# Down-projection tail of the FFN: residual accumulated into the output by DMA, and a new step order and operand placement for the last chunk

A Trainium2 kernel in Tile, reviewed for correctness before it was run.

## The reference

~~~python
import math
import jax, jax.numpy as jnp
from jax import lax
import numpy as np
D_MODEL = 1024
BATCH = 1
SEQ = 1024
DEPTH = 1
MLA_HEADS = 8
MLA_Q_LORA = 256
MLA_KV_LORA = 128
MLA_NOPE_DIM = 64
MLA_ROPE_DIM = 32
MLA_V_DIM = 64
ROPE_THETA = 10000.0
Q_BLOCK = 128
SC_DIM = 256
SC_WIDTH = 3
SSD_HEADS = 4
SSD_HEAD_DIM = 64
SSD_GROUPS = 2
SSD_STATE = 128
SSD_CONV_WIDTH = 4
SSD_CHUNK = 128
FFN_DIM = 2816
FFN_CONV_WIDTH = 3
NORM_EPS = 1e-6
MLA_QK_DIM = MLA_NOPE_DIM + MLA_ROPE_DIM
MLA_OUT = MLA_HEADS * MLA_V_DIM
SSD_DIM = SSD_HEADS * SSD_HEAD_DIM
SSD_CONV_DIM = SSD_DIM + 2 * SSD_GROUPS * SSD_STATE
SSD_IN = SSD_DIM + SSD_CONV_DIM + SSD_HEADS
IN_WIDTHS = (MLA_Q_LORA, MLA_KV_LORA, MLA_ROPE_DIM, SC_DIM, SC_DIM, SC_DIM, SSD_IN)
IN_SPLITS = tuple(int(v) for v in np.cumsum(IN_WIDTHS)[:-1])
D_IN = sum(IN_WIDTHS)
D_MIX = MLA_OUT + SC_DIM + SSD_DIM
kernel_name = "hybrid_mla_shortconv_ssd_convffn"
def rms_norm(x, w):
    xf = x.astype(jnp.float32)
    y = xf * lax.rsqrt(jnp.mean(xf * xf, axis=-1, keepdims=True) + NORM_EPS)
    return (y * w.astype(jnp.float32)).astype(x.dtype)
def causal_dwconv(u, w):
    width = w.shape[0]
    s = u.shape[1]
    up = jnp.pad(u, ((0, 0), (width - 1, 0), (0, 0)))
    out = up[:, 0:s] * w[0]
    for i in range(1, width):
        out = out + up[:, i:i + s] * w[i]
    return out
def rope(x, cos, sin):
    x1, x2 = jnp.split(x, 2, axis=-1)
    return jnp.concatenate([x1 * cos - x2 * sin, x2 * cos + x1 * sin], axis=-1).astype(x.dtype)
def mla_mixer(c_q, c_kv, k_rope, cos, sin, q_norm, w_q_up, kv_norm, w_kv_up):
    b, s, _ = c_q.shape
    q = (rms_norm(c_q, q_norm) @ w_q_up).reshape(b, s, MLA_HEADS, MLA_QK_DIM)
    q_nope = q[..., :MLA_NOPE_DIM]
    q_rope = rope(q[..., MLA_NOPE_DIM:], cos[:, :, None, :], sin[:, :, None, :])
    kv = (rms_norm(c_kv, kv_norm) @ w_kv_up).reshape(b, s, MLA_HEADS, MLA_NOPE_DIM + MLA_V_DIM)
    k_nope = kv[..., :MLA_NOPE_DIM]
    v = kv[..., MLA_NOPE_DIM:]
    k_rope = rope(k_rope, cos, sin)
    scale = MLA_QK_DIM ** -0.5
    key_idx = jnp.arange(s)
    def block(i):
        start = i * Q_BLOCK
        qn = lax.dynamic_slice_in_dim(q_nope, start, Q_BLOCK, axis=1)
        qr = lax.dynamic_slice_in_dim(q_rope, start, Q_BLOCK, axis=1)
        sc = jnp.einsum("bqhd,bkhd->bhqk", qn, k_nope) + jnp.einsum("bqhd,bkd->bhqk", qr, k_rope)
        sc = sc.astype(jnp.float32) * scale
        causal = (start + jnp.arange(Q_BLOCK))[:, None] >= key_idx[None, :]
        p = jax.nn.softmax(jnp.where(causal, sc, -jnp.inf), axis=-1)
        return jnp.einsum("bhqk,bkhd->bqhd", p.astype(v.dtype), v)
    out = lax.map(block, jnp.arange(s // Q_BLOCK))
    return out.transpose(1, 0, 2, 3, 4).reshape(b, s, MLA_OUT)
def short_conv_mixer(gate_b, gate_c, h, conv_w):
    return gate_b * causal_dwconv(gate_c * h, conv_w)
def ssd_scan(xdt, a_dt, bh, ch):
    b, s, h, p = xdt.shape
    n = bh.shape[-1]
    L = SSD_CHUNK
    c = s // L
    xdt = xdt.reshape(b, c, L, h, p)
    bh = bh.reshape(b, c, L, h, n)
    ch = ch.reshape(b, c, L, h, n)
    a_cs = jnp.cumsum(a_dt.reshape(b, c, L, h).transpose(0, 3, 1, 2), axis=-1)
    diff = a_cs[..., :, None] - a_cs[..., None, :]
    tri = jnp.tril(jnp.ones((L, L), dtype=bool))
    decay_in = jnp.exp(jnp.where(tri, diff, -jnp.inf))
    scores = jnp.einsum("bclhn,bcshn->bhcls", ch, bh) * decay_in
    y_diag = jnp.einsum("bhcls,bcshp->bclhp", scores, xdt)
    decay_to_end = jnp.exp(a_cs[..., -1:] - a_cs).transpose(0, 2, 3, 1)
    chunk_states = jnp.einsum("bclhn,bclhp->bchpn", bh * decay_to_end[..., None], xdt)
    chunk_decay = jnp.exp(a_cs[..., -1]).transpose(2, 0, 1)
    def step(state, inp):
        st, dec = inp
        return state * dec[..., None, None] + st, state
    init = jnp.zeros((b, h, p, n), chunk_states.dtype)
    _, prev = lax.scan(step, init, (chunk_states.transpose(1, 0, 2, 3, 4), chunk_decay))
    prev = prev.transpose(1, 0, 2, 3, 4)
    decay_from_start = jnp.exp(a_cs).transpose(0, 2, 3, 1)
    y_off = jnp.einsum("bclhn,bchpn->bclhp", ch, prev) * decay_from_start[..., None]
    return (y_diag + y_off).reshape(b, s, h, p)
def ssd_mixer(zxbcdt, conv_w, conv_b, dt_bias, a_log, d_skip, norm_w):
    b, s, _ = zxbcdt.shape
    z = zxbcdt[..., :SSD_DIM]
    xbc = zxbcdt[..., SSD_DIM:SSD_DIM + SSD_CONV_DIM]
    dt = zxbcdt[..., SSD_DIM + SSD_CONV_DIM:]
    xbc = jax.nn.silu(causal_dwconv(xbc, conv_w) + conv_b)
    xs = xbc[..., :SSD_DIM].reshape(b, s, SSD_HEADS, SSD_HEAD_DIM)
    heads_per_group = SSD_HEADS // SSD_GROUPS
    gn = SSD_GROUPS * SSD_STATE
    bm = jnp.repeat(xbc[..., SSD_DIM:SSD_DIM + gn].reshape(b, s, SSD_GROUPS, SSD_STATE), heads_per_group, axis=2)
    cm = jnp.repeat(xbc[..., SSD_DIM + gn:].reshape(b, s, SSD_GROUPS, SSD_STATE), heads_per_group, axis=2)
    dt = jax.nn.softplus(dt.astype(jnp.float32) + dt_bias.astype(jnp.float32))
    a = -jnp.exp(a_log.astype(jnp.float32))
    y = ssd_scan(xs * dt[..., None], dt * a, bm, cm)
    y = y + xs * d_skip[:, None]
    y = y.reshape(b, s, SSD_DIM).astype(zxbcdt.dtype)
    return rms_norm(y * jax.nn.silu(z), norm_w)
def setup_inputs(seed: int = 0) -> dict:
    key = jax.random.key(seed)
    ks = jax.random.split(key, 24)
    L = DEPTH
    def normal(k, shape, scale):
        return scale * jax.random.normal(k, shape, jnp.float32)
    def gain(k, n):
        return 1.0 + normal(k, (L, n), 0.02)
    dt0 = jnp.exp(jax.random.uniform(ks[15], (L, SSD_HEADS), jnp.float32, math.log(1e-3), math.log(1e-1)))
    return {
        "x": normal(ks[0], (BATCH, SEQ, D_MODEL), 1.0),
        "positions": jnp.broadcast_to(jnp.arange(SEQ, dtype=jnp.int32), (BATCH, SEQ)),
        "norm_mix_pre": gain(ks[1], D_MODEL),
        "norm_mix_post": gain(ks[2], D_MODEL),
        "norm_ffn_pre": gain(ks[3], D_MODEL),
        "norm_ffn_post": gain(ks[4], D_MODEL),
        "w_in": normal(ks[5], (L, D_MODEL, D_IN), D_MODEL ** -0.5),
        "mla_q_norm": gain(ks[6], MLA_Q_LORA),
        "mla_w_q_up": normal(ks[7], (L, MLA_Q_LORA, MLA_HEADS * MLA_QK_DIM), MLA_Q_LORA ** -0.5),
        "mla_kv_norm": gain(ks[8], MLA_KV_LORA),
        "mla_w_kv_up": normal(ks[9], (L, MLA_KV_LORA, MLA_HEADS * (MLA_NOPE_DIM + MLA_V_DIM)), MLA_KV_LORA ** -0.5),
        "sc_conv_w": normal(ks[10], (L, SC_WIDTH, SC_DIM), SC_WIDTH ** -0.5),
        "ssd_conv_w": normal(ks[11], (L, SSD_CONV_WIDTH, SSD_CONV_DIM), SSD_CONV_WIDTH ** -0.5),
        "ssd_conv_b": normal(ks[12], (L, SSD_CONV_DIM), 0.02),
        "ssd_dt_bias": dt0 + jnp.log(-jnp.expm1(-dt0)),
        "ssd_a_log": jnp.log(jax.random.uniform(ks[13], (L, SSD_HEADS), jnp.float32, 1.0, 16.0)),
        "ssd_d": 1.0 + normal(ks[14], (L, SSD_HEADS), 0.1),
        "ssd_norm": gain(ks[16], SSD_DIM),
        "w_out": normal(ks[17], (L, D_MIX, D_MODEL), D_MIX ** -0.5),
        "ffn_w_up": normal(ks[18], (L, D_MODEL, 2 * FFN_DIM), D_MODEL ** -0.5),
        "ffn_conv_w": normal(ks[19], (L, FFN_CONV_WIDTH, 2 * FFN_DIM), FFN_CONV_WIDTH ** -0.5),
        "ffn_conv_b": normal(ks[20], (L, 2 * FFN_DIM), 0.02),
        "ffn_w_down": normal(ks[21], (L, FFN_DIM, D_MODEL), FFN_DIM ** -0.5),
    }
def reference(x, positions, norm_mix_pre, norm_mix_post, norm_ffn_pre, norm_ffn_post, w_in,
              mla_q_norm, mla_w_q_up, mla_kv_norm, mla_w_kv_up, sc_conv_w, ssd_conv_w, ssd_conv_b,
              ssd_dt_bias, ssd_a_log, ssd_d, ssd_norm, w_out, ffn_w_up, ffn_conv_w, ffn_conv_b,
              ffn_w_down):
    inv_freq = 1.0 / (ROPE_THETA ** (jnp.arange(0, MLA_ROPE_DIM, 2, dtype=jnp.float32) / MLA_ROPE_DIM))
    ang = positions.astype(jnp.float32)[..., None] * inv_freq
    cos = jnp.cos(ang).astype(x.dtype)
    sin = jnp.sin(ang).astype(x.dtype)
    for l in range(DEPTH):
        h = rms_norm(x, norm_mix_pre[l])
        c_q, c_kv, k_rope, sc_b, sc_c, sc_h, ssd_in = jnp.split(h @ w_in[l], IN_SPLITS, axis=-1)
        y_att = mla_mixer(c_q, c_kv, k_rope, cos, sin, mla_q_norm[l], mla_w_q_up[l], mla_kv_norm[l], mla_w_kv_up[l])
        y_conv = short_conv_mixer(sc_b, sc_c, sc_h, sc_conv_w[l])
        y_ssd = ssd_mixer(ssd_in, ssd_conv_w[l], ssd_conv_b[l], ssd_dt_bias[l], ssd_a_log[l], ssd_d[l], ssd_norm[l])
        mixed = jnp.concatenate([y_att, y_conv, y_ssd], axis=-1) @ w_out[l]
        x = x + rms_norm(mixed, norm_mix_post[l])
        h = rms_norm(x, norm_ffn_pre[l])
        u = causal_dwconv(h @ ffn_w_up[l], ffn_conv_w[l]) + ffn_conv_b[l]
        gate, up = jnp.split(u, 2, axis=-1)
        x = x + rms_norm((jax.nn.silu(gate) * up) @ ffn_w_down[l], norm_ffn_post[l])
    return x
_drawn_inputs = setup_inputs
def setup_inputs(seed=0):
    import zlib
    import numpy as np
    out = dict(_drawn_inputs(seed))
    spreads = {}
    factors = {'norm_mix_post': 3.37,
     'norm_ffn_pre': 3.591,
     'norm_ffn_post': 17.573,
     'mla_q_norm': 8.0,
     'mla_kv_norm': 8.0,
     'ssd_conv_b': 3.681,
     'ssd_dt_bias': 28.208,
     'ssd_norm': 26.84,
     'ffn_conv_b': 3.464,
     'ssd_a_log': 8.0}
    for name, (base, spread) in spreads.items():
        noise = np.random.default_rng([zlib.crc32(name.encode()), seed]).standard_normal(out[name].shape)
        drawn = base * np.exp(spread * noise) if base else spread * noise
        out[name] = __import__('jax').numpy.asarray(drawn.astype(out[name].dtype))
    for name, factor in factors.items():
        out[name] = (out[name] * factor).astype(out[name].dtype)
    return out
~~~

## The kernel before

This version passed the check below.

Parts that the change does not touch are left out, as marked.

~~~python
import math
from contextlib import ExitStack
import concourse.bass as bass
import concourse.tile as tile
from concourse import mybir
from concourse._compat import with_exitstack
F32 = mybir.dt.float32
F32R = mybir.dt.float32r
BF16 = mybir.dt.bfloat16
I32 = mybir.dt.int32
AF = mybir.ActivationFunctionType
ALU = mybir.AluOpType
PSUM = bass.MemoryType.PSUM
DRAM = bass.MemoryType.DRAM
D = 1024
T = 1024
H = 8
NOPE = 64
ROPE = 32
QK = NOPE + ROPE
VD = 64
FFN = 2816
EPS = 1e-6
SCALE = QK ** -0.5
NEG = -1e30
KD = D // 128
NT = T // 128
NJ = FFN // 128
NQ = 420
_COLS = {}
# ... lines 31 to 35 left out
NCP = _n
@with_exitstack
def trunk(ctx: ExitStack, tc: tile.TileContext, x, xt, pos, cp, cst, amask, gains, wqkv, win, wqn, wqr, wkn,
# ... lines 39 to 41 left out
    def newpool(stack, name, bufs=1, **kw):
        if kw.get("space") is not DRAM:
            kw.setdefault("reuse_waits", "tile")
        return stack.enter_context(tc.tile_pool(name=name, bufs=bufs, **kw))
# ... lines 46 to 49 left out
    cpt = const.tile([128, NCP], F32, name="cpt")
    ct = const.tile([128, 384], F32, name="ct")
    post = const.tile([128, NT], I32, name="post")
# ... lines 53 to 56 left out
    ones = const.tile([128, 2], F32, name="ones")
# ... lines 58 to 61 left out
    def load_raw(src, w=1024):
        if more and more[2] % 3 == 2:
            raw = more[0].tile([128, 1024], F32, name="xraw")
        else:
            raw = wst.tile([128, 1024], F32, name="raw", bufs=2)
# ... lines 67 to 71 left out
    def split_w(raw, w=1024, eng=None):
        if more and more[1] % 4 == 3:
            hi = more[0].tile([128, 1024], F32R, name="xhi")
            lo = more[0].tile([128, 1024], F32R, name="xlo")
        else:
            hi = wst.tile([128, 1024], F32R, name="whi", bufs=3)
            lo = wst.tile([128, 1024], F32R, name="wlo", bufs=3)
# ... lines 79 to 82 left out
        return hi, lo
    def load_w(src, w=1024):
        return split_w(load_raw(src, w), w)
    def mm3(ps, ah, al, bh, bl, start, stop):
# ... lines 87 to 89 left out
    def rsqrt(sp_, v, n, tag, bufs=2):
        y = sp_.tile([128, n], F32, name=tag + "_y", bufs=bufs)
        t = sp_.tile([128, n], F32, name=tag + "_t", bufs=bufs)
# ... lines 93 to 102 left out
    def rsqrt_act(sp_, v, n, tag, bufs=2):
        y = sp_.tile([128, n], F32, name=tag + "_y", bufs=bufs)
        t = sp_.tile([128, n], F32, name=tag + "_t", bufs=bufs)
# ... lines 106 to 115 left out
    for i in range(4, 8):
        y[i] = yA.tile([128, T], F32, name=f"y{i}")
    acts = ExitStack()
    keep = newpool(acts, "keep")
    qkvT = [keep.tile([128, 2, T], F32R, name="a8", bufs=3) for _ in range(3)]
# ... lines 121 to 123 left out
    def bank(tag="sk"):
        return psA.tile([128, 512], F32, name=tag)
    ah = newpool(a, "ah", side="right")
    hh = ah.tile([128, KD, T], F32R, name="hh")
    hl = ah.tile([128, KD, T], F32R, name="hl")
    al = newpool(a, "al")
    rB = al.tile([128, T], F32, name="rB")
    cq_ss = al.tile([128, 2 * NT], F32, name="cq_ss")
    x_ss = al.tile([128, NT], F32, name="x_ss")
    crs = ExitStack()
    crp = newpool(crs, "crp")
    craw = crp.tile([128, NT, NQ], F32, name="craw")
    rope_d = dram.tile([32, T], F32, name="rope_d")
    krope_d = dram.tile([32, 2, T], F32, name="krope_d")
    qrope_d = dram.tile([2, 128, 2, T], F32, name="qrope_d")
    def mean_square(t):
        xk = st1.tile([128, D], F32, name="xk", bufs=4)
        junk = st1.tile([128, D], BF16, name="junk", bufs=1)
        sp.dma_start(out=xk, in_=x[t * 128:(t + 1) * 128, :])
        act.activation(junk, xk, AF.Square, accum_out=x_ss[:, t:t + 1])
    def angles():
        pf = al.tile([128, NT], F32, name="pf")
        dve.tensor_copy(pf, post)
        ang = al.tile([128, NT, 16], F32, name="ang")
# ... lines 148 to 150 left out
        nn = al.tile([128, NT, 16], F32, name="nn")
# ... lines 152 to 160 left out
        sc = al.tile([128, NT, 32], F32, name="sc")
        hs = al.tile([128, NT, 16], F32, name="hs")
# ... lines 163 to 167 left out
    with ExitStack() as g0:
# ... lines 169 to 171 left out
        zero = st.tile([128, 420], F32R, name="zero", bufs=1)
# ... lines 173 to 175 left out
        for k in range(KD):
            wr = st.tile([128, NQ], F32, name="wr", bufs=2)
            wh = st.tile([128, NQ], F32R, name="wh", bufs=2)
            wl = st.tile([128, NQ], F32R, name="wl", bufs=2)
            xr = st.tile([128, T], F32, name="xr", bufs=2)
# ... lines 181 to 208 left out
    if True:
        ms = small.tile([128, NT], F32, name="ms")
        dve.tensor_scalar(out=ms, in0=x_ss, scalar1=1.0 / D, scalar2=EPS, op0=ALU.mult, op1=ALU.add)
        rx = rsqrt(small, ms, NT, "rs")
    def col_to_rows(col, n, stack_pool, dst, tag):
        pt = bank()
        pe.transpose(pt[0:n, 0:128], col, ident)
        sb = stack_pool.tile([n, 128], F32, name="c_sb")
        dr = dram.tile([n, 128], F32, name=tag + "_dr")
# ... lines 218 to 221 left out
    with ExitStack() as g2:
        st = newpool(g2, "st2")
        tb = st.tile([32, T], F32, name="tb")
# ... lines 225 to 230 left out
        jk = st.tile([128, 256], BF16, name="jk")
# ... lines 232 to 235 left out
        v2 = st.tile([128, 2, NT], F32, name="v2")
        r2 = st.tile([128, NT], F32, name="r2")
# ... lines 238 to 264 left out
        kr = st.tile([128, NT, 32], F32, name="kr")
        ko = st.tile([128, NT, 32], F32, name="ko")
        kt = st.tile([128, NT, 16], F32, name="kt")
# ... lines 268 to 274 left out
        ks = st.tile([32, 2, T], F32R, name="ks")
# ... lines 276 to 283 left out
        dtv = al.tile([128, NT, 4], F32, name="dtv")
# ... lines 285 to 289 left out
    xbc = [xp.tile([128, 2, T], F32, name=f"xbc{i}") for i in range(3)]
    marks = []
    def in_tile(src, after=None):
# ... lines 293 to 300 left out
        u = ut.tile([128, T], F32, name="u")
# ... lines 302 to 311 left out
    e = al.tile([128, 32], F32, name="e")
    s_ = al.tile([128, 32], F32, name="s_")
    s2 = al.tile([128, 32], F32, name="s2")
    po = al.tile([128, 32], F32, name="po")
# ... lines 316 to 327 left out
    av = al.tile([128, 4], F32, name="av")
    act.activation(av, par("alog", 0, 4), AF.Exp)
    adt = al.tile([128, NT, 4], F32, name="adt")
# ... lines 331 to 335 left out
    acs = al.tile([128, 32], F32, name="acs")
# ... lines 337 to 339 left out
    acr = al.tile([32, 128], F32, name="acr")
    dve.tensor_copy(acr, pa2[0:32, 0:128])
    acs_d = dram.tile([NT, 4, 128], F32, name="acs_d")
    sp.dma_start(out=acs_d.rearrange("c h l -> (c h) l"), in_=acr)
    for i in range(6):
        u = in_tile(win[i], last_sq if i == 2 else None)
        if i == 1:
            tc.add_manual_dep(first_tr.ins, marks[2].ins.name,
                              mybir.DependencyInfo(mybir.DependencyClass.NoSync, mybir.DependencyReason.DATA),
                              reason="the norms of c_q and c_kv take that long")
        acc = ut.tile([128, T], F32, name="acc", bufs=1)
# ... lines 351 to 356 left out
    with ExitStack() as g4:
        st = newpool(g4, "st4")
        tb = [st.tile([128, T], F32, name=f"tb{i}") for i in range(2)]
# ... lines 360 to 366 left out
        for hf in range(2):
# ... lines 368 to 373 left out
            for j in range(2):
                t1 = st.tile([128, 512], F32, name="t1", bufs=2)
                t2 = st.tile([128, 512], F32, name="t2", bufs=1)
                qr = st.tile([128, 2, 512], F32R, name="qr", bufs=2)
# ... lines 378 to 388 left out
    vs = sd.tile([128, NT], F32, name="vs")
    for c in range(NT):
        cs = slice(c * 128, (c + 1) * 128)
        aB = sd.tile([128, 4, 128], F32, name="aB", bufs=2)
        sp.dma_start(out=aB, in_=acs_d[c].rearrange("h l -> (h l)").partition_broadcast(128))
        eB = sd.tile([128, 4, 128], F32, name="eB")
        act.activation(eB, aB, AF.Exp)
        dg = sd.tile([128, 4, 128], F32, name="dg", bufs=2)
# ... lines 397 to 405 left out
        xd = sd.tile([128, 4, 64], F32, name="xd", bufs=2)
        dve.tensor_tensor(out=xd, in0=px[:, 0:256].rearrange("p (h q) -> p h q", h=4),
                          in1=dtv[:, c, :].unsqueeze(2).broadcast_to([128, 4, 64]), op=ALU.mult)
        if c < NT - 1:
            bt = sd.tile([128, 256], F32, name="bt")
            act.copy(bt, px[:, 256:512])
            xe = sd.tile([128, 4, 64], F32, name="xe")
# ... lines 413 to 416 left out
        M = dg
# ... lines 418 to 421 left out
        if c > 0:
            Cd = sd.tile([128, 4, 128], F32, name="Cd")
# ... lines 424 to 432 left out
        if c < NT - 1:
# ... lines 434 to 437 left out
            new = sd.tile([128, 4, 64], F32, name="prev", bufs=2)
# ... lines 439 to 449 left out
        sq = sd.tile([128, 2, 128], F32, name="sq")
# ... lines 451 to 456 left out
    col_to_rows(rs, NT, small, rB2 := sd.tile([128, T], F32, name="rB2"), "r2")
# ... lines 458 to 461 left out
    for i in range(2):
# ... lines 463 to 465 left out
        acc = ut.tile([128, T], F32, name="acc", bufs=1)
# ... lines 467 to 472 left out
    for i in range(4):
        y[i] = yB.tile([128, T], F32, name=f"y{i}")
    b = ExitStack()
    psb = newpool(b, "psb", bufs=2, space=PSUM)
    def sbank(tag):
        return psb.tile([128, 512], F32, name=tag, bufs={"po": 1, "pt": 3, "S": 4}[tag])
    vp = newpool(b, "vp")
    bk = newpool(b, "bk")
    Kt = [bk.tile([QK + 32 * i, 2, T], F32R, name=f"K{i}") for i in range(2)]
    Qt = [bk.tile([QK + 32 * i, 2, T], F32R, name=f"Q{i}") for i in range(2)]
# ... lines 483 to 485 left out
    mstrip = bk.tile([128, T], F32, name="mstrip")
# ... lines 487 to 489 left out
    pdz = [[bk.tile([128, 512], F32R, name=f"pd{i}{j}") for j in range(2)] for i in range(2)]
# ... lines 491 to 493 left out
    lsum = bk.tile([128, H, NT], F32, name="lsum")
    wvb = [bk.tile([128, 512], F32R, name=f"wv{i}") for i in range(2)]
# ... lines 496 to 515 left out
    stage = {}
    def first_rows(K, hf, src):
        ts = slice(hf * 512, (hf + 1) * 512)
        act.copy(K[0:64, 0, ts], src[0:64, :])
        return dve.tensor_tensor(out=K[0:64, 1, ts], in0=src[0:64, :], in1=K[0:64, 0, ts].bitcast(F32),
                                 op=ALU.subtract)
    def project(pr):
        cs = slice(pr * 128, (pr + 1) * 128)
        kst = wk_.tile([128, T], F32, name="kst")
        qst = wk_.tile([128, T], F32, name="qst")
# ... lines 526 to 549 left out
    def prepare(h):
# ... lines 551 to 553 left out
        K, Q = Kt[eo], Qt[eo]
# ... lines 555 to 563 left out
    def a8(own):
        return own.tile([128, 4, 512], F32R, name="a8", bufs=3 if own is keep else 11)
# ... lines 566 to 573 left out
    def scores(h, g):
        K, Q = Kt[h % 2], Qt[h % 2]
        P = []
        wide = g > 1
        m = wk_.tile([128, 2 + 2 * wide], F32, name=f"m{wide}", bufs=4)
        for jj in range(2):
            j = 2 * g + jj
            n = (j + 1) * 128
            qs = slice(j * 128, (j + 1) * 128)
            p = wk_.tile([128, T], F32, name="P", bufs=7)
            first = n if n <= 512 else min(512, n - 256)
            for c, (c0, e_) in enumerate(((0, first), (first, n - first))[:1 + wide]):
                S = sbank("S")
                w = max(256, e_)
                last_score[0] = mm3(S[:, 0:w], Q[:, 0, qs], Q[:, 1, qs], K[:, 0, c0:c0 + w], K[:, 1, c0:c0 + w], True, True)
                dve.tensor_tensor_reduce(out=p[:, c0:c0 + e_], in0=S[:, 0:e_],
                                         in1=mstrip[:, T - n + c0:T - n + c0 + e_], scale=-SCALE,
                                         scalar=m[:, jj:jj + 1] if c else 3e38,
                                         op0=ALU.add, op1=ALU.min, accum_out=m[:, 2 * c + jj:2 * c + jj + 1])
            P.append(p)
        m = m[:, 2:4] if wide else m
# ... lines 595 to 600 left out
    def transposed(P, g, kk):
        pt = sbank("pt")
        if kk == g:
# ... lines 604 to 606 left out
            for jj in range(2):
                pe.transpose(pt[:, 256 + jj * 128:384 + jj * 128], P[jj][:, 2 * g * 128:(2 * g + 1) * 128], ident)
            sl = slice(128, 512)
            parts = ((2 * g, 256), (2 * g + 1, 0))
        else:
            pth = wk_.tile([128, 512], F32R, name="pth", bufs=2)
            ptl = wk_.tile([128, 512], F32R, name="ptl", bufs=2)
            for kz in range(2):
                for jj in range(2):
                    kb = 2 * kk + kz
                    pe.transpose(pt[:, kz * 256 + jj * 128:kz * 256 + (jj + 1) * 128],
                                 P[jj][:, kb * 128:(kb + 1) * 128], ident)
            sl = slice(0, 512)
            parts = ((2 * kk, 0), (2 * kk + 1, 256))
        act.copy(pth[:, sl], pt[:, sl])
        dve.tensor_tensor(out=ptl[:, sl], in0=pt[:, sl], in1=pth[:, sl].bitcast(F32), op=ALU.subtract)
        return pth, ptl, parts
    def weighted(h, g, kk, V, pth, ptl, parts):
        last = orders[h == H - 1].index(g) % 2
        if not last and kk == 0:
            po[0] = sbank("po")
        o = po[0][:, (g % 2) * 256:(g % 2 + 1) * 256]
        for z, (kb, c0) in enumerate(parts):
            pe.matmul(o, V[:, kb, h % 4, :], pth[:, c0:c0 + 256], start=kk == 0 and z == 0, stop=False)
            pe.matmul(o, V[:, kb, h % 4, :], ptl[:, c0:c0 + 256], start=False, stop=kk == g and z == 1)
        if last and kk == g:
            pr, eo = divmod(h, 2)
            G = g // 2
            tmp = wk_.tile([64, 512], F32, name="tmp")
            act.copy(tmp, po[0][64:128, :])
            dve.tensor_tensor(out=y[pr][eo * 64:eo * 64 + 64, G * 512:(G + 1) * 512], in0=po[0][0:64, :], in1=tmp,
                              op=ALU.add)
            if eo and G == (h < H - 1):
                normalise(pr)
    def normalise(pr):
# ... lines 642 to 648 left out
        li = wk_.tile([128, 2 * NT], F32, name="li")
# ... lines 650 to 652 left out
        lr = wk_.tile([16, 128], F32, name="lr")
        dve.tensor_copy(lr, pt[0:16, 0:128])
        ld = dram.tile([2, T], F32, name="ld", bufs=2)
        rows_out[0] = sp.dma_start(out=ld.rearrange("a (j q) -> (a j) q", q=128), in_=lr)
        lB = wk_.tile([128, T], F32, name="lB")
        for eo in range(2):
            spread[0] = sp.dma_start(out=lB[eo * 64:(eo + 1) * 64, :], in_=ld[eo].partition_broadcast(64))
        dve.tensor_tensor(out=y[pr], in0=y[pr], in1=lB, op=ALU.mult)
    cnt = [0]
# ... lines 662 to 665 left out
    def drain(n):
        while len(queue) > n:
            weighted(*queue.pop(0))
    prepared = prepare(0)
    orders = (0, 1, 2, 3), (3, 2, 1, 0)
    steps = [(h, g) for h in range(H) for g in orders[h == H - 1]]
    ahead = [scores(*steps[i]) for i in range(1)]
    for i, (h, g) in enumerate(steps):
        if i % 4 == 0:
            if h % 4 == 0:
                drain(0)
                V = vp.tile([128, NT, 4, 128], F32R, name="V")
# ... lines 678 to 682 left out
            if h + 1 < H:
                prepared = prepare(h + 1)
        if i + 1 < len(steps):
            ahead.append(scores(*steps[i + 1]))
        P = ahead.pop(0)
        for kk in range(g + 1):
# ... lines 689 to 695 left out
    psc = newpool(cpool, "psc", space=PSUM)
    def cbank():
        return psc.tile([128, 512], F32, name="cb", bufs=6)
    x2_d = dram.tile([T, D], F32, name="x2_d")
    cw = ExitStack()
    split_y(1, 1, ac)
    split_y(3, 1, ac)
# ... lines 703 to 713 left out
    gpost = cgp.tile([128, D], F32, name="gpost")
    sp.dma_start(out=gpost, in_=gains[0].partition_broadcast(128))
    cwk = newpool(cw, "cwk")
    gpre = cwk.tile([128, D], F32, name="gpre")
    sp.dma_start(out=gpre, in_=gains[1].partition_broadcast(128))
    ops = {"11": [a8(ac), a8(ac)], "21": [a8(ac), a8(ac)]}
    hrow = [None] * NT
    H0, H1 = slice(0, 512), slice(512, 1024)
    def put(nm, src, t):
        if nm not in ops:
            own = {"T2": (keep, keep), "22": (keep, ac)}.get(nm, (ac, ac))
            ops[nm] = [a8(o_) for o_ in own]
        ts = slice((t % 4) * 128, (t % 4 + 1) * 128)
        pt = psc.tile([128, 512], F32, name="tp", bufs=2)
        for q in range(4):
            pe.transpose(pt[:, q * 128:(q + 1) * 128], src[:, q * 128:(q + 1) * 128], ident)
        hA, hB = ops[nm]
        ptv = pt.rearrange("p (k t) -> p k t", k=4)
        act.copy(hA[:, :, ts], ptv)
        dve.tensor_tensor(out=hB[:, :, ts], in0=ptv, in1=hA[:, :, ts].bitcast(F32), op=ALU.subtract)
    def sum_put(nm, t, eng, late=False):
# ... lines 735 to 738 left out
        if nm == "T1":
            dst, a_, b_ = h1[:, H0], h1[:, H0], h0[:, H0]
        elif nm == "T2":
            dst, a_, b_ = h1[:, H0], h1[:, H1], h1[:, H0]
        elif nm == "T3":
            dst, a_, b_ = h0[:, H0], h1[:, H0], h0[:, H0]
        else:
            dst = cwk.tile([128, 512], F32, name="t4", bufs=2) if t < 6 else h0[:, H1]
# ... lines 747 to 752 left out
    def out_weights(g):
        r = {k: wk[k] for k in korder[g][:3 if g else 4]}
        for k in korder[g][len(r):]:
            r[k] = split_w(load_raw(wout[k]), eng=dve if k % 2 or not g else pool)
        wk.clear()
        wk.update(r)
        return r
    def out_products(g, grp, ws):
        po = [[cbank(), cbank()] for _ in grp]
        for ki, k in enumerate(korder[g]):
            wh, wl = ws[k]
            for i, t in enumerate(grp):
                w_ = ysp[t // 2, k // 4][:, k % 4, :]
                c0 = (t % 2) * 128
                for dh in range(2):
                    ds = slice(dh * 512, (dh + 1) * 512)
                    mm3(po[i][dh], w_[:, c0:c0 + 128], w_[:, 256 + c0:384 + c0], wh[:, ds], wl[:, ds], ki == 0, ki == 7)
        return po
    def load_x(grp):
        r = []
        for t in grp:
            for dh in range(2):
                xk = cxk.tile([128, 512], F32, name="xk", bufs=5)
                act.dma_start(out=xk, in_=x[t * 128:(t + 1) * 128, dh * 512:(dh + 1) * 512])
                r.append(xk)
        return r
    def norms(grp, po, xks):
        jk = cwk.tile([128, 512], BF16, name="jk2")
        n = len(grp)
        def mean(ss):
            v = cwk.tile([128, 3], F32, name="v1", bufs=2)
            dve.tensor_tensor(out=v[:, 0:n], in0=ss[:, 0:n, 0], in1=ss[:, 0:n, 1], op=ALU.add)
            dve.tensor_scalar(out=v[:, 0:n], in0=v[:, 0:n], scalar1=1.0 / D, scalar2=EPS, op0=ALU.mult, op1=ALU.add)
            return rsqrt_act(cwk, v[:, 0:n], n, f"rn{n}")
        ss1 = cwk.tile([128, 3, 2], F32, name="ss1", bufs=2)
        ss2 = cwk.tile([128, 3, 2], F32, name="ss2", bufs=2)
        for i, t in enumerate(grp):
            if t in (0, 4, 6, 7):
                m = cwk.tile([128, D], F32, name="mxa", bufs=2)
            elif t in (1, 5):
                m = cmr.tile([128, D], F32, name="mxb", bufs=2)
            else:
                m = cwk.tile([128, D], F32, name="mxc", bufs=2)
            hrow[t] = m
            for dh in range(2):
                ds = slice(dh * 512, (dh + 1) * 512)
                act.activation(jk, po[i][dh], AF.Square, accum_out=ss1[:, i, dh:dh + 1])
                dve.tensor_tensor(out=m[:, ds], in0=po[i][dh], in1=gpost[:, ds], op=ALU.mult)
        r1 = mean(ss1)
        for i, t in enumerate(grp):
            m = hrow[t]
            for dh in range(2):
                ds = slice(dh * 512, (dh + 1) * 512)
                dve.scalar_tensor_tensor(out=m[:, ds], in0=m[:, ds], scalar=r1[:, i:i + 1], in1=xks[2 * i + dh],
                                         op0=ALU.mult, op1=ALU.add)
                act.activation(jk, m[:, ds], AF.Square, accum_out=ss2[:, i, dh:dh + 1])
            act.dma_start(out=x2_d[t * 128:(t + 1) * 128, :], in_=m)
        r2 = mean(ss2)
        for c_ in (H0, H1):
            for i, t in enumerate(grp):
# ... lines 813 to 815 left out
                if t < 4:
                    put("11" if c_ is H0 else "21", m, t)
    grps = ((0, 1, 4), (5, 2, 3), (6, 7))
    with tc.issue_after(spread[0].ins), tc.issue_after(last_exp[0].ins):
# ... lines 820 to 823 left out
    norms(grps[0], po, xks)
    sum_put("T1", 4, pool)
    sum_put("T2", 4, pool)
    po = out_products(1, grps[1], ws)
    xks = load_x(grps[1])
    ws = out_weights(2)
    sum_put("22", 4, None)
    sum_put("T3", 4, pool)
    t4 = sum_put("T4", 4, pool, True)
    norms(grps[1], po, xks)
    sum_put("T1", 5, dve)
# ... lines 835 to 840 left out
    g_d = dram.tile([NJ, 128, T], F32, name="g_d")
    NE = 3
# ... lines 843 to 856 left out
    def wide_split():
        if more[1] % 4 == 3:
            r = more[0].tile([128, 1024], F32R, name="xhi"), more[0].tile([128, 1024], F32R, name="xlo")
        else:
            r = wst.tile([128, 1024], F32R, name="whi", bufs=3), wst.tile([128, 1024], F32R, name="wlo", bufs=3)
        more[1] += 1
        return r
    def half_split():
        return (ft.tile([128, 512], F32R, name="hh_", bufs=2), ft.tile([128, 512], F32R, name="hl_", bufs=2))
    def low(eng, lo, src, hi):
        eng.tensor_tensor(out=lo, in0=src, in1=hi.bitcast(F32), op=ALU.subtract)
    def ew(eng, dst, a_, b_, op):
        eng.tensor_tensor(out=dst, in0=a_, in1=b_, op=op)
    SUB, ADD = ALU.subtract, ALU.add
    def sab_weights(w, rg, ru, eng):
        ew(eng, ru[:, H0], ru[:, H0], ru[:, H1], ADD)
        ew(eng, ru[:, H1], ru[:, H0], rg[:, H0], SUB)
        tb = split_w(ru, eng=dve if w is wts[2] else pool)
        w.update({"S1": half(tb, H0), "S2": half(tb, H1)})
    def scd_weights(w, rg, ru):
        eng = dve if w is wts[2] else pool
        s1 = ft.tile([128, 512], F32, name="s1")
        ew(dve, s1, ru[:, H0], ru[:, H1], ADD)
        ew(dve, ru[:, H0], rg[:, H0], ru[:, H0], SUB)
        ew(dve, s1, s1, rg[:, H0], SUB)
        ew(dve, rg[:, H1], rg[:, H1], s1, SUB)
        d_ = half_split()
        act.copy(d_[0], rg[:, H1])
        low(eng, d_[1], rg[:, H1], d_[0])
        c_ = split_w(ru, eng=eng)
        w.update({"S3": half(c_, H0), "22": half(c_, H1), "S4": half(d_, H0)})
    def product(ps, a_, b_, w, start, c=slice(0, 512)):
        wh, wl = w[a_]
        hA, hB = ops[b_]
        for k in range(4):
            for i, (l_, r_) in enumerate(((wh, hA), (wh, hB), (wl, hA))):
                pe.matmul(ps[:, c], l_[:, k, :], r_[:, k, c], start=start and k == 0 and i == 0,
                          stop=k == 3 and i == 2, skip_group_check=not start or c.stop - c.start < 512)
    def conv(dst, i, u):
        act.activation(dst, u, AF.Identity, scale=par("fcw", i * 3 + 2), bias=par("fcb", i))
        taps(dst, u, "fcw", i, 3)
    def pair_first(j, w):
        ug = fu.tile([128, T], F32, name="ug", bufs=3)
# ... lines 900 to 903 left out
        product(a_, "12", "21", w, True)
        ew(dve, ug[:, H0], a_, ug[:, H0], ADD)
        return ug, b_
    def pair_s4(w, ug, b_, c_, uu):
        product(c_, "S4", "22", w, False)
        ew(dve, ug[:, H1], c_, ug[:, H1], ADD)
        product(b_, "S3", "T3", w, False)
        ew(dve, uu[:, H1], b_, uu[:, H1], ADD)
    def pair_end(j, w, ug, b_, c_, uu):
        product(b_, "22", "T4", w, False)
        act.copy(uu[:, H0], b_)
        gate(j, ug, uu, fa.tile([128, T], F32, name="cg", bufs=2), ft.tile([128, T], F32, name="cu"))
# ... lines 916 to 920 left out
    def gated(j, ug, uu, cg, cu):
        if j < NJ - 2:
            ew(dve, uu, cg, cu, ALU.mult)
            sp.dma_start(out=g_d[j], in_=uu)
        else:
            ew(dve, ug, cg, cu, ALU.mult)
# ... lines 927 to 952 left out
    for j in range(NE):
        uu = ft.tile([128, T], F32, name="uu", bufs=3)
# ... lines 955 to 965 left out
    by_hand = ExitStack()
    by_hand.enter_context(tc.manual_schedule(engines={pe.engine, act.engine, dve.engine, sp.engine}))
    p = Pair()
    p.ug, p.b, p.c, p.uu, p.w = *fst[NE - 1], *cu_[NE - 1], wts[NE - 1]
    prev, a_ = None, None
    rg, ru = raws(NE)
    for j in range(NE - 1, NJ):
# ... lines 973 to 976 left out
        if prev:
            act.copy(prev.uu[:, H0], prev.b)
        if a_ is not None:
            ew(dve, p.ug[:, H0], a_, p.ug[:, H0], ADD)
        if more_:
            s1 = ft.tile([128, 512], F32, name="s1")
            s1w = half_split()
            ew(dve, s1, ru[:, H0], ru[:, H1], ADD)
            ew(dve, ru[:, H0], rg[:, H0], ru[:, H0], SUB)
            low(dve, ta[1], rg, ta[0])
            ew(dve, rg[:, H0], s1, rg[:, H0], SUB)
        if prev:
            cu = ft.tile([128, T], F32, name="cu")
# ... lines 990 to 997 left out
        if final_:
            p.c = cbank()
            p.uu = fu.tile([128, T], F32, name="ug", bufs=3)
# ... lines 1001 to 1005 left out
        if j >= NE:
            if final_:
                ew(dve, p.uu[:, H1], p.b, p.uu[:, H1], ADD)
            product(p.c, "S4", "22", p.w, False)
            ew(dve, p.ug[:, H1], p.c, p.ug[:, H1], ADD)
        if more_:
            p.cg = fa.tile([128, T], F32, name="cg", bufs=2)
# ... lines 1013 to 1019 left out
            n.ug = fu.tile([128, T], F32, name="ug", bufs=3)
# ... lines 1021 to 1026 left out
            if j >= NE:
                ew(dve, p.uu[:, H1], p.b, p.uu[:, H1], ADD)
            ew(dve, rg[:, H1], rg[:, H1], rg[:, H0], SUB)
            low(dve, tc_[1], ru, tc_[0])
            act.copy(td[0], rg)
            low(dve, td[1], rg, td[0])
            if j < NJ - 2:
                n.c = cbank()
                n.uu = ft.tile([128, T], F32, name="uu", bufs=3)
                product(n.c, "S1", "T1", n.w, True)
                act.copy(n.uu[:, H1], n.c)
                a_ = psc.tile([128, 512], F32, name="tp", bufs=2)
# ... lines 1039 to 1046 left out
    cgs = [fa.tile([128, T], F32, name="cg", bufs=2) for _ in range(2)]
# ... lines 1048 to 1051 left out
    ds_ = ExitStack()
    xp = {3: newpool(ds_, "x3p", bufs=6)}
    dka = newpool(ds_, "dka", bufs=2)
    for i in (2, 1, 4):
        xp[i] = newpool(ds_, f"x{i}p", bufs=6)
    ab = newpool(ds_, "ab")
    dkb = newpool(ds_, "dkb")
    acc = [ab.tile([128, D], F32, name=f"acc{t}") for t in range(NT)]
    X = {}
    def load_x(i, p_):
        x_ = X[i, p_] = xp[i].tile([128, 1024], F32, name=f"x{i}")
        r_, c_ = 2 * p_ + (i in (2, 4)), H1 if i > 2 else H0
        sp.dma_start(out=x_[:, H0], in_=g_d[r_][:, c_])
        return sp.dma_start(out=x_[:, H1], in_=wdn[r_][:, H0 if i < 3 else H1])
    def store_late():
        j, g = late_g.pop(0)
        return sp.dma_start(out=g_d[j], in_=g)
    nsplit = 0
    def slot(extra=None):
        nonlocal nsplit
        if extra is not None:
            return [xp[extra].tile([128, 1024], F32, name=f"x{extra}").bitcast(F32R) for _ in range(2)]
        i = nsplit % 6
        nsplit += 1
        if i < 3:
            return wst.tile([128, 1024], F32R, name="whi", bufs=3), wst.tile([128, 1024], F32R, name="wlo", bufs=3)
        pl = dka if i < 5 else dkb
        return pl.tile([128, 1024], F32R, name="oh"), pl.tile([128, 1024], F32R, name="ol")
    def split(src, extra=None):
        o = slot(extra)
        act.copy(o[0], src)
        low(dve, o[1], src, o[0])
        return o
    O = {}
    def load_next(i, p_):
        if p_ in chunks[0]:
            load_x(i, p_ + n0)
            if p_ == chunks[0][-1] and p_ + 1 + n0 in chunks[1]:
                load_x(i, p_ + 1 + n0)
    def s1t1(p_):
        y_ = X["s", p_] = wst.tile([128, 1024], F32, name="raw", bufs=2)
        ew(dve, y_[:, H0], X[3, p_][:, H0], X[4, p_][:, H0], ADD)
        ew(dve, y_[:, H1], X[3, p_][:, H1], X[1, p_][:, H1], SUB)
    def s3t3(p_):
        ew(dve, X[3, p_][:, H0], X[1, p_][:, H0], X[3, p_][:, H0], SUB)
        ew(dve, X[3, p_][:, H1], X[4, p_][:, H1], X[3, p_][:, H1], SUB)
    def s2t2(p_):
        ew(dve, X[1, p_][:, H0], X[4, p_][:, H0], X[3, p_][:, H0], SUB)
        ew(dve, X[1, p_][:, H1], X[1, p_][:, H1], X[3, p_][:, H1], ADD)
    def s4t4(p_):
        ew(dve, X[2, p_], X[2, p_], X[1, p_], SUB)
        load_next(1, p_)
    SRC = {"P2": ((2, 0), (2, 0)), "P1": ((1, 0), (1, 0)), "P5": (("s", 1), ("s", 1)), "P6": ((1, 1), (1, 1)),
           "P7": ((3, 1), (3, 1)), "P3": ((2, 1), (4, 0)), "P4": ((4, 0), (2, 1))}
    SUMS = {"P5": s1t1, "P7": s3t3, "P6": s2t2, "P3": s4t4}
    def tok(ps, t, ol, or_, start, stop, more_):
        ts = slice(t * 128, (t + 1) * 128)
        for i, (l_, r_) in enumerate(((ol[0], or_[0]), (ol[0], or_[1]), (ol[1], or_[0]))):
            pe.matmul(ps[t], l_[:, ts], r_[:, H1], start=start and i == 0, stop=stop and i == 2,
                      skip_group_check=more_)
    chunks = (range(0, 5), range(5, 11))
    steps = []
    for ch in chunks:
        steps += [("c", "P2", p_) for p_ in ch]
        for p_ in ch:
            steps += [("b", "P1", p_), ("c", "P5", p_)]
        steps += [("b", q_, p_) for q_ in ("P6", "P7") for p_ in ch]
        if ch is chunks[-1]:
            steps += [("c", "P3", p_) for p_ in ch]
        else:
            for p_ in ch:
                steps += [("c", "P3", p_), ("b", "P4", p_)]
    at = {(q_, p_): k for k, (_, q_, p_) in enumerate(steps)}
    n0 = len(chunks[0])
    units = []
    for k, (_, q_, p_) in enumerate(steps):
        for s_ in SRC[q_]:
            u_ = s_ + (p_,)
            if u_ not in [v[0] for v in units]:
                units.append((u_, k))
    LEAD = 4
    before = {}
    def do(k, f, *a_):
        before.setdefault(max(k, 0), []).append((f, a_))
    for ci, ch in enumerate(chunks):
        k0 = at["P2", ch[0]]
        n = len(ch)
        for i, p_ in enumerate(ch):
            do(at["P1", p_] - LEAD + (-1 if ci else 1), s1t1, p_)
            do(k0 + n - LEAD + 2 + 13 * i // 5, s3t3, p_)
            do(k0 + n - LEAD + 2 + 13 * i // 5, s2t2, p_)
            do(at["P7", ch[0]] + (i - 5 if ci else 2 * i - 1), s4t4, p_)
    for p_ in chunks[0]:
        load_x(2, p_)
    for p_ in chunks[0]:
        for i in (1, 3, 4):
            load_x(i, p_)
        if late_g:
            store_late()
    nu = 0
    fin = None
    xk = {}
    def prepare_to(k):
        nonlocal nu
        while nu < len(units) and units[nu][1] <= k + (LEAD if units[nu][1] < at["P3", chunks[-1][0]] else 7):
            (i, v, p_), k_ = units[nu]
            extra = None
            if k_ >= at["P3", chunks[-1][0]]:
                m = nu - (len(units) - 12)
                extra = 1 if m < 3 else 3 if m < 6 else None
            O[i, v, p_] = split(X[i, p_], extra)
            nu += 1
            if (i, v) in ((2, 1), (3, 1), (4, 0)):
                load_next(i, p_)
    def gather(ps, t, row, c, copy):
        dst = acc[row + t][:, c]
        if copy:
            act.copy(dst, ps[t])
        else:
            ew(dve, dst, ps[t], dst, ADD)
    def squares(t, c):
        jk = fin.tile([128, 512], BF16, name="fjk")
        act.activation(jk, acc[t][:, c], AF.Square, accum_out=ssd_[:, t, c is H1:(c is H1) + 1])
    def gained(t, c):
        ew(dve, acc[t][:, c], acc[t][:, c], gfin[:, c], ALU.mult)
    def load_x2(t):
        xk[t] = fin.tile([128, D], F32, name="fx", bufs=3)
        sp.dma_start(out=xk[t], in_=x2_d[t * 128:(t + 1) * 128, :])
    def scales(t, n=1):
        v = fin.tile([128, 4], F32, name="fv", bufs=2)[:, 0:n]
        ew(dve, v, ssd_[:, t:t + n, 0], ssd_[:, t:t + n, 1], ADD)
        dve.tensor_scalar(out=v, in0=v, scalar1=1.0 / D, scalar2=EPS, op0=ALU.mult, op1=ALU.add)
        return rsqrt_act(fin, v, n, f"fr{n}")
    def finish(t, r, cs):
        for c in cs:
            dve.scalar_tensor_tensor(out=acc[t][:, c], in0=acc[t][:, c], scalar=r, in1=xk[t][:, c], op0=ALU.mult,
                                     op1=ALU.add)
            (act if c is H0 else sp).dma_start(out=out[t * 128:(t + 1) * 128, c], in_=acc[t][:, c])
    prepare_to(-2)
    act.copy(last[2][:, H0], b_last)
    cpool.close()
# ... lines 1193 to 1195 left out
    for k, (bk_, q_, p_) in enumerate(steps):
        ci = p_ >= n0
        ch = chunks[ci]
        for f, a_ in before.get(k, ()):
            f(*a_)
        prepare_to(k)
        first = (p_ == ch[0]) and q_ in ("P2", "P1", "P5")
        if first:
            pool_ = psb_ if bk_ == "b" else psc_
            bank[bk_] = [pool_.tile([128, 512], F32, name="p" + bk_) for _ in range(4)]
        ps = bank[bk_]
        stop = p_ == ch[-1]
        (i, v), (i2, v2) = SRC[q_]
        for t in range(4):
            tok(ps, t, O[i, v, p_], O[i2, v2, p_], first, stop, q_ not in ("P2", "P1", "P5"))
        if stop:
            for row, c in {"P2": ((0, H0),), "P1": ((0, H0),), "P6": ((0, H1),), "P5": ((4, H1),), "P7": ((4, H1),),
                           "P3": ((0, H1),), "P4": ((4, H0),)}[q_]:
                for t in range(4):
                    gather(ps, t, row, c, not ci and q_ in ("P2", "P6", "P5", "P4"))
        if not ci and q_ == "P7" and p_ == ch[0]:
            gate(*last, *cgs)
            store_late()
            fr.close()
            fin = newpool(ds_, "fin")
            gfin = fin.tile([128, D], F32, name="gfin")
            sp.dma_start(out=gfin, in_=gains[2].partition_broadcast(128))
            ssd_ = fin.tile([128, NT, 2], F32, name="ssd")
        if ci:
            n = len(ch)
            if q_ == "P6" and p_ == ch[0]:
                for t in range(4):
                    squares(t, H0)
            if q_ == "P6" and p_ in ch[1:5]:
                gained(p_ - ch[1], H0)
            if q_ == "P3" and p_ == ch[0]:
                for t in range(4):
                    squares(4 + t, H1)
                for t in range(3):
                    load_x2(t)
            if q_ == "P3" and p_ in ch[1:5]:
                gained(4 + p_ - ch[1], H1)
    ps = bank["b"]
    for t in range(4):
        squares(t, H1)
    ch = chunks[-1]
    for t in range(4):
        for p_ in ch:
            tok(ps, t, O[4, 0, p_], O[2, 1, p_], False, p_ == ch[-1], True)
        if t == 0:
            r = scales(0, 4)
            for u in range(4):
                gained(u, H1)
                finish(u, r[:, u:u + 1], (H0, H1))
                if u < 1:
                    load_x2(3)
            for u in (4, 5):
                load_x2(u)
        gather(ps, t, 4, H0, False)
        squares(4 + t, H0)
        gained(4 + t, H0)
        r = scales(4 + t)
        finish(4 + t, r, (H1, H0))
        if t < 2:
            load_x2(6 + t)
    by_hand.close()
    ds_.close()
_INS = ("x", "xt", "pos", "cp", "cst", "amask", "gains", "wqkv", "win", "wqn", "wqr", "wkn", "wv", "wout",
        "wup", "wdn")
def _layout(i):
    import numpy as np
    f = np.float32
    L = {}
# ... lines 1269 to 1272 left out
    cp = np.zeros((128, NCP), f)
    def put(name, arr, at=0):
        c = _COLS[name] + at
        cp[:, c:c + arr.shape[1]] = arr
    def cols(v):
# ... lines 1278 to 1293 left out
    low = r[:, None] > r[None, :]
    L["cst"] = np.concatenate([np.eye(128, dtype=f), np.where(low, 0.0, 1.0).astype(f),
                               np.where(low, NEG, 0.0).astype(f)], axis=1)
    L["amask"] = np.concatenate([np.zeros((128, T - 128), f), np.where(low.T, NEG, 0.0).astype(f)], axis=1)
    L["gains"] = np.stack([np.asarray(i[k])[0] for k in ("norm_mix_post", "norm_ffn_pre", "norm_ffn_post")])
    w = np.asarray(i["w_in"])[0]
# ... lines 1300 to 1319 left out
def kernel(**inputs):
# ... lines 1321 to 1324 left out
    args = [nc.dram_tensor("in_" + k, v.shape, mybir.dt.from_np(v.dtype), kind="ExternalInput").ap()
            for k, v in arrays.items()]
    o = nc.dram_tensor("out_0", (T, D), F32, kind="ExternalOutput").ap()
# ... lines 1328 to 1332 left out
~~~

## The change

The change shortens the tail of the FFN down projection. The residual rows are written straight to `out`, and the normalised FFN rows are added by accumulating DMAs, so the `x2_d` scratch, its reloads and the separate gain multiply disappear. In the last chunk P3 runs before P7, so the first four row tiles can be normalised and stored while P7 is still on the tensor engine. The last 18 split operands get an explicit slot table that reuses the dead `x1`, `x2`, `x3` and `x4` tiles.

~~~diff
--- before.py
+++ after.py
@@ -695,9 +695,8 @@
     cpool = ExitStack()
     psc = newpool(cpool, "psc", space=PSUM)
     def cbank():
         return psc.tile([128, 512], F32, name="cb", bufs=6)
-    x2_d = dram.tile([T, D], F32, name="x2_d")
     cw = ExitStack()
     split_y(1, 1, ac)
     split_y(3, 1, ac)
     with tc.issue_after(rows_out[0].ins), tc.issue_after(last_exp[0].ins):
@@ -805,9 +804,9 @@
                 ds = slice(dh * 512, (dh + 1) * 512)
                 dve.scalar_tensor_tensor(out=m[:, ds], in0=m[:, ds], scalar=r1[:, i:i + 1], in1=xks[2 * i + dh],
                                          op0=ALU.mult, op1=ALU.add)
                 act.activation(jk, m[:, ds], AF.Square, accum_out=ss2[:, i, dh:dh + 1])
-            act.dma_start(out=x2_d[t * 128:(t + 1) * 128, :], in_=m)
+            act.dma_start(out=out[t * 128:(t + 1) * 128, :], in_=m)
         r2 = mean(ss2)
         for c_ in (H0, H1):
             for i, t in enumerate(grp):
                 m = hrow[t][:, c_]
@@ -1066,20 +1065,20 @@
     def store_late():
         j, g = late_g.pop(0)
         return sp.dma_start(out=g_d[j], in_=g)
     nsplit = 0
-    def slot(extra=None):
+    def slot(where=None):
         nonlocal nsplit
-        if extra is not None:
-            return [xp[extra].tile([128, 1024], F32, name=f"x{extra}").bitcast(F32R) for _ in range(2)]
-        i = nsplit % 6
-        nsplit += 1
+        if isinstance(where, tuple):
+            return [xp[i].tile([128, 1024], F32, name=f"x{i}").bitcast(F32R) for i in where]
+        i = nsplit % 6 if where is None else where
+        nsplit += where is None
         if i < 3:
             return wst.tile([128, 1024], F32R, name="whi", bufs=3), wst.tile([128, 1024], F32R, name="wlo", bufs=3)
         pl = dka if i < 5 else dkb
         return pl.tile([128, 1024], F32R, name="oh"), pl.tile([128, 1024], F32R, name="ol")
-    def split(src, extra=None):
-        o = slot(extra)
+    def split(src, where=None):
+        o = slot(where)
         act.copy(o[0], src)
         low(dve, o[1], src, o[0])
         return o
     O = {}
@@ -1114,12 +1113,13 @@
     for ch in chunks:
         steps += [("c", "P2", p_) for p_ in ch]
         for p_ in ch:
             steps += [("b", "P1", p_), ("c", "P5", p_)]
-        steps += [("b", q_, p_) for q_ in ("P6", "P7") for p_ in ch]
+        steps += [("b", "P6", p_) for p_ in ch]
         if ch is chunks[-1]:
             steps += [("c", "P3", p_) for p_ in ch]
-        else:
+        steps += [("b", "P7", p_) for p_ in ch]
+        if ch is not chunks[-1]:
             for p_ in ch:
                 steps += [("c", "P3", p_), ("b", "P4", p_)]
     at = {(q_, p_): k for k, (_, q_, p_) in enumerate(steps)}
     n0 = len(chunks[0])
@@ -1139,28 +1139,26 @@
         for i, p_ in enumerate(ch):
             do(at["P1", p_] - LEAD + (-1 if ci else 1), s1t1, p_)
             do(k0 + n - LEAD + 2 + 13 * i // 5, s3t3, p_)
             do(k0 + n - LEAD + 2 + 13 * i // 5, s2t2, p_)
-            do(at["P7", ch[0]] + (i - 5 if ci else 2 * i - 1), s4t4, p_)
+            do(at["P6", ch[0]] + i - 3 if ci else at["P7", ch[0]] + 2 * i - 1, s4t4, p_)
     for p_ in chunks[0]:
         load_x(2, p_)
     for p_ in chunks[0]:
         for i in (1, 3, 4):
             load_x(i, p_)
         if late_g:
             store_late()
+    z_ = len(units) - 18
+    places = dict(zip(range(z_, z_ + 18), ((1, 1), (1, 1), (1, 1), 0, 1, 2, (2, 4), (2, 4), (2, 4), (2, 4), (2, 4), 5,
+                                           3, 4, (3, 3), 3, (3, 3), 4)))
     nu = 0
     fin = None
-    xk = {}
     def prepare_to(k):
         nonlocal nu
-        while nu < len(units) and units[nu][1] <= k + (LEAD if units[nu][1] < at["P3", chunks[-1][0]] else 7):
+        while nu < len(units) and units[nu][1] <= k + (LEAD if nu < z_ else 6 if nu < z_ + 12 else 3):
             (i, v, p_), k_ = units[nu]
-            extra = None
-            if k_ >= at["P3", chunks[-1][0]]:
-                m = nu - (len(units) - 12)
-                extra = 1 if m < 3 else 3 if m < 6 else None
-            O[i, v, p_] = split(X[i, p_], extra)
+            O[i, v, p_] = split(X[i, p_], places.get(nu))
             nu += 1
             if (i, v) in ((2, 1), (3, 1), (4, 0)):
                 load_next(i, p_)
     def gather(ps, t, row, c, copy):
@@ -1168,26 +1166,22 @@
         if copy:
             act.copy(dst, ps[t])
         else:
             ew(dve, dst, ps[t], dst, ADD)
+    FULL = slice(0, 1024)
     def squares(t, c):
         jk = fin.tile([128, 512], BF16, name="fjk")
         act.activation(jk, acc[t][:, c], AF.Square, accum_out=ssd_[:, t, c is H1:(c is H1) + 1])
-    def gained(t, c):
-        ew(dve, acc[t][:, c], acc[t][:, c], gfin[:, c], ALU.mult)
-    def load_x2(t):
-        xk[t] = fin.tile([128, D], F32, name="fx", bufs=3)
-        sp.dma_start(out=xk[t], in_=x2_d[t * 128:(t + 1) * 128, :])
     def scales(t, n=1):
         v = fin.tile([128, 4], F32, name="fv", bufs=2)[:, 0:n]
         ew(dve, v, ssd_[:, t:t + n, 0], ssd_[:, t:t + n, 1], ADD)
         dve.tensor_scalar(out=v, in0=v, scalar1=1.0 / D, scalar2=EPS, op0=ALU.mult, op1=ALU.add)
         return rsqrt_act(fin, v, n, f"fr{n}")
-    def finish(t, r, cs):
+    def finish(t, r, *cs):
         for c in cs:
-            dve.scalar_tensor_tensor(out=acc[t][:, c], in0=acc[t][:, c], scalar=r, in1=xk[t][:, c], op0=ALU.mult,
-                                     op1=ALU.add)
-            (act if c is H0 else sp).dma_start(out=out[t * 128:(t + 1) * 128, c], in_=acc[t][:, c])
+            dve.scalar_tensor_tensor(out=acc[t][:, c], in0=acc[t][:, c], scalar=r, in1=gfin[:, c], op0=ALU.mult,
+                                     op1=ALU.mult)
+            pool.dma_start(out=out[t * 128:(t + 1) * 128, c], in_=acc[t][:, c], accum_op=ALU.add)
     prepare_to(-2)
     act.copy(last[2][:, H0], b_last)
     cpool.close()
     psb_ = newpool(ds_, "psb", bufs=4, space=PSUM)
@@ -1220,45 +1214,31 @@
             fin = newpool(ds_, "fin")
             gfin = fin.tile([128, D], F32, name="gfin")
             sp.dma_start(out=gfin, in_=gains[2].partition_broadcast(128))
             ssd_ = fin.tile([128, NT, 2], F32, name="ssd")
-        if ci:
-            n = len(ch)
-            if q_ == "P6" and p_ == ch[0]:
+        if ci and q_ == "P6" and p_ == ch[0]:
+            for t in range(4):
+                squares(t, H0)
+        if ci and q_ == "P7":
+            i = p_ - ch[0]
+            if i == 1:
                 for t in range(4):
-                    squares(t, H0)
-            if q_ == "P6" and p_ in ch[1:5]:
-                gained(p_ - ch[1], H0)
-            if q_ == "P3" and p_ == ch[0]:
-                for t in range(4):
-                    squares(4 + t, H1)
-                for t in range(3):
-                    load_x2(t)
-            if q_ == "P3" and p_ in ch[1:5]:
-                gained(4 + p_ - ch[1], H1)
+                    squares(t, H1)
+            elif i == 2:
+                r = scales(0, 4)
+                finish(0, r[:, 0:1], FULL)
+            elif 2 < i < 6:
+                finish(i - 2, r[:, i - 2:i - 1], FULL)
     ps = bank["b"]
     for t in range(4):
-        squares(t, H1)
-    ch = chunks[-1]
+        squares(4 + t, H1)
     for t in range(4):
         for p_ in ch:
             tok(ps, t, O[4, 0, p_], O[2, 1, p_], False, p_ == ch[-1], True)
-        if t == 0:
-            r = scales(0, 4)
-            for u in range(4):
-                gained(u, H1)
-                finish(u, r[:, u:u + 1], (H0, H1))
-                if u < 1:
-                    load_x2(3)
-            for u in (4, 5):
-                load_x2(u)
         gather(ps, t, 4, H0, False)
         squares(4 + t, H0)
-        gained(4 + t, H0)
         r = scales(4 + t)
-        finish(4 + t, r, (H1, H0))
-        if t < 2:
-            load_x2(6 + t)
+        finish(4 + t, r, *((FULL,) if t < 3 else (H1, H0)))
     by_hand.close()
     ds_.close()
 _INS = ("x", "xt", "pos", "cp", "cst", "amask", "gains", "wqkv", "win", "wqn", "wqr", "wkn", "wv", "wout",
         "wup", "wdn")
~~~

## The check

The check is the build for the chip, then a run in the instruction-level simulator with its race detector on. The run must end, and the outputs must be finite and agree with the reference within bounds. The ways it can end:

A. it passes
B. a data race: two accesses to the same memory (SBUF, PSUM or DRAM) that nothing orders, a PSUM bank conflict among them
C. a semaphore race: a wait that different increments can meet, or an increment or clear that is not ordered with a wait and can change what the wait sees
D. deadlock or hang: instructions wait on each other for ever, whether the build finds the cycle, the simulator stops, or the run times out
E. NaN or inf turns up in an output or on the way
F. wrong values: finite, but they differ from the reference by more than the check allows
G. a read of memory that was never written or still holds another tile's data, or an access out of bounds
H. the build refuses the kernel: no space, an operand or instruction that the hardware rules do not allow, or a check of the builder such as low-precision accumulation
I. the chip stops the program with an error

## The review, before the run

**Residual through `out`.** `act.dma_start(out=out[...], in_=m)` must land before `pool.dma_start(..., accum_op=ALU.add)`. `m` is normalised in place afterwards, so its next writer must wait for that DMA. DVE later writes `acc` in `finish`, and the pool DMA waits for DVE. The order therefore holds transitively even if `out` itself were untracked. The Trainium skill's page "DMA: Bandwidth & Descriptors" ties accumulation to the GpSimd queue, which is the queue used. Each element of `out` gets one accumulate, since rows are disjoint and row 7's two halves are disjoint columns.

**Numerics.** `acc*r*gfin` added to x2 equals the old expression. The squares are still taken before the gain.

**Step order.** Chunk 0 takes k=0..34. Chunk 1 has P2 at 35..40, P1/P5 at 41..52, P6 at 53..58, P3 at 59..64 and P7 at 65..70. Bank `c` carries P5 then P3, and bank `b` carries P1, P6, P7, P4, so the swap mixes no sums. `squares(t, H1)` at k=66 follows P3's gather at k=64. `ch` after the loop is still the last chunk.

**In-place sums.** For chunk 1, `s2t2` runs at 39, 41, 44, 46, 49, 52 and `s4t4` at 50..55. The (1,0) splits come before `s2t2`. The (2,1) splits come after `s4t4`.

**Slot table.** There are 77 units and `z_`=59. Units 59..70 are the P3/P4 operands, which live until the final P4 loop. Units 71..76 are P7.
- `x2`/`x4`: units 65..69 each find a tile freed by an earlier split. Safe.
- `x3`: unit 73 takes the slots of X[3,5] and X[3,6], unit 75 those of X[3,7] and X[3,8]. Safe.
- `whi`/`wlo`, `dka`, `dkb`: some writes wait for matmuls a little later in the code. Those matmuls do not depend on the waiting write, so there is no cycle.

**`x1`, the least trusted place.** Units 59, 60 and 61 are placed at `(1, 1)`, so they take all six `x1` slots. X[1,5..10] hold those slots until each tile's `s4t4`, the last reader of X[1,p].

The new line `at["P6", ch[0]] + i - 3 if ci` puts `s4t4(5+i)` at 50+i, so `s4t4(10)` is in `before[55]`.

At k=53 `prepare_to` stops at unit 58, because 58 > 53+4. At k=54 it takes unit 58. It then takes units 59 and 60 (59 ≤ 60) and units 61 and 62 (60 ≤ 60), because the lead is now 6.

By then `s4t4(5)`..`s4t4(9)` have been issued, so five `x1` slots can come free. Units 59 and 60 take four, and unit 61's high half takes the fifth. Unit 61's low half is first written by `low(dve, o[1], src, o[0])`. The only slot left for it is X[1,10]'s.

X[1,10] is still to be read by `ew(dve, X[2, p_], X[2, p_], X[1, p_], SUB)` at k=55. Both instructions are on DVE, and `tc.manual_schedule(engines={pe.engine, act.engine, dve.engine, sp.engine})` keeps DVE in code order. The `low` waits for a release that only a later DVE instruction can give.

None of the `(1, 1)` operands can leave early, since O[2,1,5], O[4,0,5] and O[2,1,6] are read in the final P4 loop. The old version had `s4t4(10)` at k=59 and its first `x1` split at k=60, so it had no such overlap. An offset of `i - 4`, or a lead of 5, would clear it here.

The build's scheduler should report this as a slot deadlock. It is harmless only if the manual section may reorder DVE, which its purpose speaks against.

Chances: A 12%, B 3%, C 1%, D 76%, E 1%, F 2%, G 2%, H 3%, I 0%.

Forecast: D.

## The result

The version deadlocked.

~~~text
DeadlockException: Deadlock detected!
Tile x1_9358 (needed by I-9360, InstTensorTensor from kernel.py::866) is waiting for a slot of tag 'x1' (without tag= or offset=, a tile's tag is its name) of pool 'x1p' (bufs=6); all of that tag's slots are held by x1_8805, x1_9349, x1_9350, x1_9353, x1_9354, x1_9357.
Tile x2_9402 (needed by I-9404, InstTensorCopy from kernel.py::1081) is waiting for a slot of tag 'x2' (without tag= or offset=, a tile's tag is its name) of pool 'x2p' (bufs=6); all of that tag's slots are held by x2_8721, x2_8767, x2_8812, x2_8850, x2_8853, x2_9398.
If the tiles on a line above must be live at the same time, raise bufs= for their tag or give some of them another tag.
  line 1308, in kernel: with tile.TileContext(nc) as tc:
~~~

## The repair

A later version passed the same check. Against the failing version:

~~~diff
--- before.py
+++ after.py
@@ -1134,19 +1134,19 @@
     def do(k, f, *a_):
         before.setdefault(max(k, 0), []).append((f, a_))
     for ci, ch in enumerate(chunks):
         k0 = at["P2", ch[0]]
         n = len(ch)
         for i, p_ in enumerate(ch):
             do(at["P1", p_] - LEAD + (-1 if ci else 1), s1t1, p_)
             do(k0 + n - LEAD + 2 + 13 * i // 5, s3t3, p_)
             do(k0 + n - LEAD + 2 + 13 * i // 5, s2t2, p_)
-            do(at["P6", ch[0]] + i - 3 if ci else at["P7", ch[0]] + 2 * i - 1, s4t4, p_)
+            do(at["P6", ch[0]] + i - 5 if ci else at["P7", ch[0]] + 2 * i - 1, s4t4, p_)
     for p_ in chunks[0]:
         load_x(2, p_)
     for p_ in chunks[0]:
         for i in (1, 3, 4):
             load_x(i, p_)
         if late_g:
             store_late()
     z_ = len(units) - 18
     places = dict(zip(range(z_, z_ + 18), ((1, 1), (1, 1), (1, 1), 0, 1, 2, (2, 4), (2, 4), (2, 4), (2, 4), (2, 4), 5,
~~~

## Why

The fault is in two placements that the change moved past each other. The table `places` sends units 59, 60 and 61 to `(1, 1)`, so each takes two `x1` slots. The new line `at["P6", ch[0]] + i - 3 if ci` decides when the old contents of `x1` are read for the last time.

There are six slots, held at that point by X[1,5] to X[1,10]. In the last chunk `s4t4` reads each of them through `ew(dve, X[2, p_], X[2, p_], X[1, p_], SUB)`. P6 begins at k=53, so `s4t4(5)` to `s4t4(10)` sit at k=50 to 55.

At k=54 the `before` list runs `s4t4(9)`, and then `prepare_to(54)` starts. It takes unit 58, then units 59 and 60 (59 ≤ 54+6), then 61 and 62 (60 ≤ 54+6). Units 59 to 61 ask for six `x1` slots when only five can be free.

In code order, the waiter is unit 61's `low(dve, o[1], src, o[0])`, in `prepare_to(54)`. The last reader of the holder X[1,10] is `s4t4(10)`, in the `before` list of k=55, which is later. Both are DVE instructions inside `tc.manual_schedule`, which covers `dve.engine`. DVE stops at the `low`, the subtraction behind it never issues, and X[1,10] is never released.

The message agrees item by item. Each split makes two tiles, a copy and a subtraction, so the numbers run in fours. `x1_9349`/`x1_9350` are unit 59, `x1_9353`/`x1_9354` are unit 60, and `x1_9357` is the high half of unit 61. `x1_9358`, needed by an `InstTensorTensor`, is its low half. The one old holder, `x1_8805`, is X[1,10].

The second line is a consequence. Units 65 and 66 are taken at k=56. `x2_9398` is unit 65's, in the slot X[2,5] left. `x2_9402`, needed by ACT's copy, is unit 66's. The next slot would come from X[2,6], whose last reader is the very `low` of unit 61 that is stuck. So `x2` needs no extra buffer.

The repair changes one expression, `i - 3` to `i - 5`; every other line it prints is context. `s4t4` now sits at k=48 to 53. `s4t4(10)` and the unit 58 split both stand ahead of unit 59 in code order, so all six slots can be released without any later DVE work.

The moved subtraction still gets the right operand. `s2t2` for the same pieces sits at k=39, 41, 44, 46, 49 and 52, so each `s4t4` still follows its `s2t2`, and only reads of X[1,p] lie between. This cures the cycle and silences nothing.

An offset of `i - 4` would, by the same count, put `s4t4(10)` in the list of k=54, ahead of `prepare_to(54)`, and also clear this cycle (not run). The evidence does not settle why `i - 5` was used, nor whether raising `bufs=6` for `x1`, as the tool suggests, would fit in SBUF (not run). The accumulating DMAs, the new step order and the `finish` rewrite are unchanged between the failing and the passing version.

## On a chip

The build stops, so there is no program to load, and nothing shown ran on a chip. If the same order were issued with semaphore waits, VectorE would wait for an increment owed by an instruction behind it in its own queue, and the kernel would hang. That rests on the code and on the Trainium skill's page "TensorE: Matmul & The Clock Gate", which says the VectorE queue is strict FIFO.

## The review in hindsight

The review was right, in letter and in mechanism. The step that decided it was counting `prepare_to(54)` with real numbers: "Units 59 and 60 take four, and unit 61's high half takes the fifth", which leaves the low half waiting for X[1,10]. It then placed both sides in code order, k=54 against `s4t4(10)` at k=55, both on DVE. The tool names the same waiter, the same five new holders and one old one.

It also compared the earlier version, with `s4t4(10)` at k=59 and the first `x1` split at k=60, which isolates what the change altered. Of the two fixes it named, an earlier offset and a shorter lead, the repair took the offset, by two steps where the review named one.

It did not foresee the second reported line. Its remark that units 65 to 69 each find a tile freed by an earlier split holds for unit 65 even so, but for units 66 to 69 it needs DVE to get past unit 61, and the second line is a knock-on of the same stop.

## What to carry to other kernels

When dead tiles' slots are reused for new operands under a fixed engine order, list each old tile's last reader and each new tile's first write, and put both in code order on their engine. If the first write can get no other slot and the last reader stands after it in the same in-order queue, the slot can never come free. Recount whenever a prefetch lead or a step offset changes, because one trip of overlap is enough. When a deadlock report has several lines, take for each the holder due to be freed next and find its last reader: where that reader stands behind the waiter on the waiter's own in-order engine, the line is a cycle by itself, and the others may merely follow from it.
